# A change to a kernel

A Trainium2 kernel in Tile. Each change is traced through the code before it is run; then its result is given, and at the end why.

## The inputs

From the reference program:

~~~python
D_MODEL = 1024
BATCH = 1
SEQ = 512
DEPTH = 2
GRID_W = 64
CTX_LEN = 256
D_FF = 4 * D_MODEL
N_MOD = 6
MLA_HEADS = 8
QK_NOPE = 64
QK_ROPE = 32
QK_DIM = QK_NOPE + QK_ROPE
V_DIM = 64
MLA_WIDTH = MLA_HEADS * V_DIM
Q_LORA = 256
KV_LORA = 128
AXIS_DIM = QK_ROPE // 2
ROPE_THETA = 10000.0
Q_BLOCK = 128
SM_SCALE = 1.0 / math.sqrt(QK_DIM)
CONF_WIDTH = 256
CONF_K = 31
SC_WIDTH = 256
SC_K = 3
MIX_WIDTH = MLA_WIDTH + CONF_WIDTH + SC_WIDTH
Q_END = Q_LORA
KV_START = Q_END
KV_END = KV_START + KV_LORA
ROPE_END = KV_END + QK_ROPE
CONF_END = ROPE_END + 2 * CONF_WIDTH
IN_WIDTH = CONF_END + 3 * SC_WIDTH
EPS = 1e-6
DEPTH_2 = 1
HEAD_DIM = 64
ROPE_DIMS = HEAD_DIM // 4
ROPE_THETA_2 = 500000.0
NORM_EPS = 1e-6
NEG_INF = -1e30
NSA_HEADS = 8
NSA_KV_GROUPS = 2
NSA_Q_PER_KV = NSA_HEADS // NSA_KV_GROUPS
CMP_BLOCK = 32
CMP_STRIDE = 16
CMP_HIDDEN = 256
SLC_BLOCK = 64
SLC_TOPN = 16
FORCE_SCORE = 1e3
WIN = 512
NSA_QBLOCK = 64
DIL_PATTERNS = ((128, 1), (512, 4), (2048, 16))
def setup_inputs(seed=0):
    out = dict(first_inputs(seed))
    for name, value in second_inputs(seed + 1).items():
        if name != "x":
            out[name + "_2"] = value
    return out
def setup_inputs(seed=0):
    import zlib
    import numpy as np
    out = dict(_drawn_inputs(seed))
    spreads = {}
    factors = {'g_q': 4.124,
     'conf_dw_b': 3.534,
     'conf_ln_b': 4.733,
     'norm1_g_2': 4.546,
     'nsa_q_norm_2': 8.0,
     'nsa_k_norm_2': 8.0,
     'cmp_pe_k_2': 6.522,
     'dil_q_norm_2': 8.0,
     'dil_k_norm_2': 8.0,
     'cmp_pe_v_2': 6.922,
     'norm2_g_2': 8.0}
    for name, (base, spread) in spreads.items():
        noise = np.random.default_rng([zlib.crc32(name.encode()), seed]).standard_normal(out[name].shape)
        drawn = base * np.exp(spread * noise) if base else spread * noise
        out[name] = __import__('jax').numpy.asarray(drawn.astype(out[name].dtype))
    for name, factor in factors.items():
        out[name] = (out[name] * factor).astype(out[name].dtype)
    return out
~~~

## The kernel

This version passes the check below. Parts that the changes do not touch are left out, as marked.

~~~python
import numpy as np
import concourse.bass as bass
import concourse.tile as tile
from concourse import mybir
F32 = mybir.dt.float32
F32R = mybir.dt.float32r
BF16 = mybir.dt.bfloat16
AF = mybir.ActivationFunctionType
OP = mybir.AluOpType
AX = mybir.AxisListType
PSUM = bass.MemoryType.PSUM
D, S, SC, T = 1024, 512, 256, 768
NK = 8
EPS = 1e-6
SM = 96 ** -0.5
HD = 64 ** -0.5
NEG = -1e30
VSIZES = (("g_pre_mix", 8), ("g_post_mix", 8), ("g_pre_mlp", 8), ("g_post_mlp", 8), ("b_mod", 48),
          ("g_q", 2), ("g_kv", 1), ("conf_dw_b", 2), ("conf_ln_g", 2), ("conf_ln_b", 2), ("g_branch", 8),
          ("conf_dw_w", 62), ("sc_dw_w", 6))
VOFF = {}
_o = 0
for _l in range(2):
    for _n, _c in VSIZES:
        VOFF[_l, _n] = (_o, _c)
        _o += _c
for _n, _c in (("c", 16), ("norm1_g_2", 8), ("norm2_g_2", 8), ("hn", 10), ("pe", 32)):
    VOFF[_n] = (_o, _c)
    _o += _c
NV = _o
NG = 36
ALL = [(0, 512), (512, 768)]
LAT = [(256, 512), (512, 768)]
NRAW = 3
NWH = 3
NG2 = 32
NGA = 6
NCONV = 6
NOH = 2
TBW = 16
NTB = S // TBW
DIL_ORDER = (9, 8, 11, 10, 13, 12, 15, 14, 17, 16, 19, 18)
GATE_ORDER = tuple(20 + 2 * d + i for i in range(2) for d in range(8))
WIN_ORDER = (0, 1, 4, 5, 6, 7, 2, 3, 8, 9, 10, 11, 12, 13)
PEER_NS = 3620
ROUTE_NS = 800
SHARE = 3
def tiles_of(w):
    k, n = w.shape
    return w.reshape(k // 128, 128, n // 128, 128).transpose(2, 1, 0, 3)
def cols(a):
    return np.asarray(a, np.float32).reshape(-1, 128).T
def axial_tables():
    f = np.float32
    row = np.repeat(np.arange(8), 64).astype(f)
    col = np.tile(np.arange(64), 8).astype(f)
# ... lines 57 to 64 left out
    tq = np.concatenate([np.ones((64, T), f), c, s], 0)
    tk = np.concatenate([c, s, np.zeros((64, T), f)], 0)
    return tq, tk
def pack(inp):
    i = {k: np.asarray(v) for k, v in inp.items()}
    o = {}
    o["xT"] = i["x"][0].T.reshape(8, 128, S)
    o["cT"] = i["ctx"][0].T.reshape(8, 128, SC)
    vec = []
    for l in range(2):
        for n, c in VSIZES:
            a = i[n][l]
            if n in ("conf_dw_w", "sc_dw_w"):
                vec.append(a.T.reshape(2, 128, -1).transpose(1, 0, 2).reshape(128, -1))
            else:
                vec.append(cols(a))
    vec.append(np.stack([cols(i["c"][0]), cols(i["c_ctx"])], -1).reshape(128, 16))
    vec.append(cols(i["norm1_g_2"]))
    vec.append(cols(i["norm2_g_2"]))
    hn = [i["nsa_q_norm_2"][None], i["nsa_k_norm_2"], i["dil_q_norm_2"], i["dil_k_norm_2"]]
    vec.append(np.tile(np.concatenate(hn, 0).T, (2, 1)))
    for n in ("cmp_pe_k_2", "cmp_pe_v_2"):
        vec.append(i[n].reshape(2, 16, 64).transpose(0, 2, 1).reshape(128, 16))
    o["vec"] = np.concatenate(vec, 1)
    o["wmod"] = i["w_mod"].reshape(2, 2, 4, 128, 24, 256).transpose(0, 4, 1, 3, 2, 5)
    pr = np.array([(j // 16) * 16 + (j % 16 + 8) % 16 for j in range(32)])
    w = i["w_in"]
    z = np.zeros((2, D, 64), np.float32)
    kr = w[:, :, 384:416]
    sec = [w[:, :, 256:384], kr, kr[:, :, pr], z, w[:, :, 0:256]]
    a, g = w[:, :, 416:672], w[:, :, 672:928]
# ... lines 96 to 103 left out
    o["win"] = np.stack([tiles_of(w[l]) for l in range(2)])
    q = i["w_q_b"].reshape(2, 2, 128, 8, 96)
    q = np.concatenate([q, q[..., 64 + pr]], -1)
    o["wqb"] = q.reshape(2, 2, 128, 2, 4, 128).transpose(0, 3, 2, 4, 1, 5).reshape(2, 2, 128, 8, 128)
    kv = i["w_kv_b"].reshape(2, 128, 8, 128)
    o["wkb"] = np.concatenate([kv[..., :64], np.zeros((2, 128, 8, 64), np.float32)], -1)
    o["wvb"] = kv[..., 64:].reshape(2, 128, 512)
# ... lines 111 to 113 left out
    tq, tk = axial_tables()
# ... lines 115 to 127 left out
def rope2_tables(pos):
    f = np.float32
    inv = (f(500000.0) ** (-(np.arange(8, dtype=f) * f(2.0) / f(16)))).astype(f)
    ang = pos.astype(f)[None, :] * inv[:, None]
    n = len(pos)
    c = np.ones((64, n), f)
    s = np.zeros((64, n), f)
    c[0:8] = c[8:16] = np.cos(ang)
    s[0:8], s[8:16] = -np.sin(ang), np.sin(ang)
    return np.tile(c, (2, 1)), np.tile(s, (2, 1))
def pack2(i, o):
# ... lines 139 to 143 left out
    mg = w[:, 3608:5656]
# ... lines 145 to 186 left out
    iota = np.tile(np.arange(128), (128, 1))
# ... lines 188 to 195 left out
class K:
    def __init__(self, tc, a, out):
        self.tc, self.nc, self.a, self.out = tc, tc.nc, a, out
        self.es = __import__("contextlib").ExitStack()
        self.cp = self.es.enter_context(tc.tile_pool(name="cp", bufs=1))
        self.ps = self.es.enter_context(tc.tile_pool(name="ps", bufs=4, space=PSUM))
        self.wp = self.es.enter_context(tc.tile_pool(name="wp", bufs=3))
        self.s1 = self.es.enter_context(__import__("contextlib").ExitStack())
        self.sp = self.s1.enter_context(tc.tile_pool(name="sp", bufs=2))
        self.n = 0
        self.alt = False
    def nm(self, s):
        self.n += 1
        return f"{s}_{self.n}"
    def acc(self):
        return self.ps.tile([128, 1024], F32, tag="a", name=self.nm("a"), bufs=2)
    def acc1(self):
        return self.ps.tile([128, 512], F32, tag="b", name=self.nm("b"), bufs=4)
    def t(self, tag, shape, dt=F32, bufs=None, pool=None):
        if pool is None and 512 < shape[-1] <= T:
            return self.sp.tile([128, T], dt, tag="g", name=self.nm(tag), bufs=NG)[:, :shape[-1]]
        return (pool or self.sp).tile(shape, dt, tag=tag, name=self.nm(tag), bufs=bufs)
    def split(self, raw, shape):
        nc = self.nc
        hi = self.t("wh", shape, F32R, NWH, self.wp)
        lo = self.t("wl", shape, F32R, NWH, self.wp)
        nc.scalar.copy(hi, raw)
        nc.vector.tensor_tensor(lo, raw, hi, op=OP.subtract)
        return hi, lo
    def wunit(self, ap, shape=(128, 8, 128)):
        raw = self.t("raw", list(shape), F32, NRAW, self.wp)
        self.nc.sync.dma_start(out=raw, in_=ap)
        return self.split(raw, list(shape))
    def take(self, key, hold=False):
        if not self.ready:
            self.ready.append((self.plan[0][0], self.plan.popleft()[1]()))
        k, w = self.ready.popleft()
        assert k == key, (k, key)
        self.held += hold
        while self.plan and len(self.ready) + self.held + (not hold) < NWH:
            self.ready.append((self.plan[0][0], self.plan.popleft()[1]()))
        return w
    def plan_layer(self, l):
        a = self.a
        r = [(("win", l, j), a["win"][l, j]) for j in WIN_ORDER]
        r += [(("wv", l), a["wvb"][l], (128, 512)), (("wk", l), a["wkb"][l])]
        r += [(("wq", l, i), a["wqb"][l, i]) for i in range(2)]
        r += [(("wo", l, i, k), a["wo"][l, k]) for i in range(2) for k in range(8)]
        for g in range(8):
            r += [(("w1", l, 4 * g + u), a["w1"][l, 4 * g + u]) for u in range(4)]
            for i in range(2 if g == 7 else 1):
                r += [(("w2", l, g, dd), a["w2"][l, g, dd].rearrange("p k (e n) -> p (k e) n", n=128)) for dd in range(4)]
        self.plan.extend((x[0], lambda x=x: self.wunit(*x[1:])) for x in r)
    def mm3(self, outs, w, x, start, stop):
        nc = self.nc
        for xi, wi in ((0, 0), (1, 0), (0, 1)):
            for o, xx in zip(outs, x):
                nc.tensor.matmul(o, w[wi], xx[xi], start=start and xi == 0 and wi == 0, stop=stop and wi == 1)
    def rstd(self, mean_ps, n):
        nc = self.nc
        v = self.t("rs_v", [128, T])[:, :n]
        y = self.t("rs_y", [128, T])[:, :n]
        nc.scalar.activation(y, mean_ps, AF.Abs_reciprocal_sqrt, bias=self.eps)
        nc.scalar.activation(v, y, AF.Square)
        nc.vector.scalar_tensor_tensor(v, mean_ps, EPS, v, op0=OP.add, op1=OP.mult)
        nc.vector.scalar_tensor_tensor(y, v, 3.0, y, op0=OP.subtract, op1=OP.mult)
        return y
    def ones_mean(self, src, n, dim):
        p = self.acc1() if n <= 512 else self.acc()
        o = self.ones[dim]
        for a in range(0, n, 512):
            b = min(a + 512, n)
            self.nc.tensor.matmul(p[:, a:b], o, src[:, a:b], start=True, stop=True)
        return p[:, :n]
    def sumsq(self, chunks, n):
        acc = None
        for c in chunks:
            acc = self.sumsq_add(acc, c, n)
        return acc
    def sumsq_add(self, acc, c, n):
        nc = self.nc
        s = self.t("ssq" if acc is None else "sqt", [128, T])[:, :n]
        nc.scalar.activation(s, c, AF.Square)
        if acc is None:
            return s
        nc.vector.tensor_tensor(acc, acc, s, op=OP.add)
        return acc
    def setup(self):
        nc, a, cp = self.nc, self.a, self.cp
        self.vec = cp.tile([128, NV], F32, name="vec")
        nc.sync.dma_start(out=self.vec, in_=a["vec"])
        self.vecn = cp.tile([128, NV], F32, name="vecn")
        nc.vector.tensor_scalar(self.vecn, self.vec, -0.5, None, op0=OP.mult)
        cst = cp.tile([128, 258], F32, name="cst")
        nc.gpsimd.dma_start(out=cst, in_=a["cst"])
        self.eye = cst[:, 0:128]
        self.msel = cst[:, 256:258]
        self.sel = cp.tile([128, 128], F32R, name="sel")
        nc.vector.tensor_copy(self.sel, cst[:, 128:256])
        self.tq = self.sp.tile([128, T], F32, name="tq")
        nc.gpsimd.dma_start(out=self.tq, in_=a["tq"])
        self.ones = {}
        for d in (1024, 512, 256, 128):
            o = cp.tile([128, 128], F32, name=f"ones{d}")
            nc.gpsimd.memset(o, 1.0 / d)
            self.ones[d] = o
        self.eps = cp.tile([128, 1], F32, name="eps")
        nc.gpsimd.memset(self.eps, EPS)
        self.x = []
        for k in range(8):
            x = cp.tile([128, S], F32, name=f"x{k}")
            nc.sync.dma_start(out=x, in_=a["xT"][k])
            self.x.append(x)
        self.load_xc()
        o, _ = VOFF["c"]
        self.cs = cp.tile([128, 8, 32], F32, name="cs")
        nc.gpsimd.memset(self.cs, 0.0)
        nc.scalar.activation(self.cs[:, :, 0:2], self.vec[:, o:o + 16].rearrange("p (k s) -> p k s", s=2), AF.Silu)
    def load_xc(self):
        self.xc = []
        for i in range(0, 8, 3):
            t = self.t("xc", [128, T])
            for k in range(i, min(i + 3, 8)):
                c = t[:, (k - i) * SC:(k - i) * SC + SC]
                self.nc.sync.dma_start(out=c, in_=self.a["cT"][k])
                self.xc.append(c)
    def xa(self, k, c0, c1):
        return self.xc[k][:, c0:c1] if c1 <= SC else self.x[k][:, c0 - SC:c1 - SC]
    def pipe(self, tasks):
        live, now = [], 0
        end = object()
        def go(g):
            n = next(g, end)
            if n is not end:
                live.append((now + n, g))
# ... lines 331 to 338 left out
        while live:
            now = min(d for d, _ in live)
            due, live[:] = [x for x in live if x[0] <= now], [x for x in live if x[0] > now]
            for _, x in due:
                go(x)
    def adv(self, n=1000):
        while n and self.bg:
            if next(self.bg[0], self) is self:
                self.bg.popleft()
                return
            n -= 1
    def g(self, l, name):
        o, c = VOFF[(l, name)] if l is not None else VOFF[name]
        return self.vecn[:, o:o + c]
    def v(self, l, name):
        o, c = VOFF[(l, name)] if l is not None else VOFF[name]
        return self.vec[:, o:o + c]
    def mod_load(self, l, g):
        r = []
        for kh in range(2):
            w = self.t("mraw", [128, 4, 256], F32, 2, self.sp)
            self.nc.sync.dma_start(out=w, in_=self.a["wmod"][l, g, kh])
            r.append(w)
        return r
    def mod_group(self, l, g, ws):
        nc = self.nc
        p = self.acc1()
        for kh in range(2):
            for j in range(4):
                nc.tensor.matmul(p[32 * j:32 * j + 32, 0:256], self.cs[:, 4 * kh + j, :], ws[kh][:, j, :],
                                 start=kh == 0, stop=kh == 1, tile_position=(0, 32 * j))
        row = self.t("mrow", [128, 256], bufs=2)
        nc.scalar.copy(row, p[:, :256])
        q = p[:, 256:]
        for c in range(2):
            nc.tensor.transpose(q[:, c * 128:c * 128 + 128], row[:, c * 128:c * 128 + 128], self.eye)
        m = self.mod[l][:, 2 * g:2 * g + 2, :]
        nc.vector.tensor_reduce(m, q.rearrange("p (c j r) -> p c r j", c=2, j=4)[:, :, 0:2, :], axis=AX.X, op=OP.add)
        b = self.v(l, "b_mod")[:, 2 * g:2 * g + 2]
        nc.vector.tensor_tensor(m, m, b[:, :, None].to_broadcast([128, 2, 2]), op=OP.add)
    def mods(self, todo):
        def step(i):
            if self.mw is None:
                self.mw = todo[i], self.mod_load(*todo[i])
            assert self.mw[0] == todo[i]
            self.mod_group(*todo[i], self.mw[1])
            self.mw = (todo[i + 1], self.mod_load(*todo[i + 1])) if i + 1 < len(todo) else None
        return [lambda i=i: step(i) for i in range(len(todo))]
    def tick(self, upto=1000):
        if self.fq and self.nfq < upto:
            self.nfq += 1
            self.fq.popleft()()
    def mod_fold(self, l, j, gname, plus_one, k0, k1):
        r = self.cp.tile([128, k1 - k0, 2], F32, name=self.nm("mf"))
        g = self.g(l, gname)[:, k0:k1, None].to_broadcast([128, k1 - k0, 2])
        m = self.mod[l][:, 8 * j + k0:8 * j + k1, :]
        if plus_one:
            self.nc.vector.scalar_tensor_tensor(r, m, 1.0, g, op0=OP.add, op1=OP.mult)
        else:
            self.nc.vector.tensor_tensor(r, m, g, op=OP.mult)
        return r
    def fold(self, l, j, gname, plus_one, k):
        key = l, j, k // 2
        if key not in self.folds:
            self.folds[key] = self.mod_fold(l, j, gname, plus_one, k // 2 * 2, k // 2 * 2 + 2)
        return self.folds[key][:, k % 2]
    def hbuf(self):
        return (self.t("hh", [128, T], F32R), self.t("hl", [128, T], F32R))
    def pieces(self, r):
        return [(s, max(r[0], a), min(r[1], b)) for s, a, b in ((1, 0, SC), (0, SC, T)) if r[0] < b and r[1] > a]
    def prenorm(self, l, j, gname, mean, hs, rg):
        nc = self.nc
        x0, x1 = rg
        r = self.rstd(mean, x1 - x0)
        sh = self.mod[l][:, 8 * j:8 * j + 8, :]
        for k in range(8):
            gs = self.fold(l, j + 1, gname, True, k)
            t = self.t("pn_t", [128, T])
            for s, a, b in self.pieces(rg):
                hi, lo = hs[k][0][:, a:b], hs[k][1][:, a:b]
                u = t[:, a - x0:b - x0]
                nc.vector.scalar_tensor_tensor(u, self.xa(k, a, b), gs[:, s:s + 1], r[:, a - x0:b - x0], op0=OP.mult, op1=OP.mult)
                nc.scalar.activation(hi, u, AF.Identity, bias=sh[:, k, s:s + 1])
                nc.vector.scalar_tensor_tensor(lo, u, sh[:, k, s:s + 1], hi, op0=OP.add, op1=OP.subtract)
            yield
    def chain(self, l, j, gname, Y, ssq, nxt, hs, rg):
        nc = self.nc
        x0, x1 = rg
        w = x1 - x0
        r = self.rstd(self.ones_mean(ssq, w, 1024), w)
        mean = None
# ... lines 430 to 440 left out
        else:
            self.mean[rg] = mean
    def meansq_x(self, p, k, rg):
        nc = self.nc
        x0, x1 = rg
        w = x1 - x0
        s = self.t("sqt", [128, T])[:, :w]
        if k == 0:
            p = self.acc1()[:, :w]
        for _, a, b in self.pieces(rg):
            nc.scalar.activation(s[:, a - x0:b - x0], self.xa(k, a, b), AF.Square)
        nc.tensor.matmul(p, self.ones[1024], s, start=k == 0, stop=k == 7)
        return p
    def lin(self, ap, hs, R, w=None, ks=None):
        if w is None:
            w = self.wunit(ap)
        self.alt = not self.alt
        if self.alt:
            p = self.acc()
            outs = [p[:, 512 * i:512 * i + x1 - x0] for i, (x0, x1) in enumerate(R)]
        else:
            outs = [self.acc1()[:, :x1 - x0] for x0, x1 in R]
        nk = len(hs)
        for n, k in enumerate(ks or range(nk)):
            self.mm3(outs, (w[0][:, k, :], w[1][:, k, :]),
                     [(hs[k][0][:, x0:x1], hs[k][1][:, x0:x1]) for x0, x1 in R], n == 0, n == nk - 1)
        return outs
    def unit(self, u, hs, R):
        for p, (x0, x1) in zip(self.lin(None, hs, R, self.take(u[0])), R):
            u[1](p, x0, x1)
    def stagger(self, units, hs, stages, n, upto):
        ws = []
        for i, u in enumerate(units):
            ws.append(self.take(u[0], i + 1 < len(units)))
        for i, stage in enumerate(stages):
            for j, rg in stage:
                units[j][1](self.lin(None, hs, [rg], ws[j])[0], *rg)
                self.adv(n)
                self.tick(upto)
            if i + 1 < len(stages):
                self.adv()
        self.held -= len(units) - 1
    def to_hilo(self, src, n, dst=None):
        hi, lo = dst or (self.t("hi", [128, T], F32R)[:, :n], self.t("lo", [128, T], F32R)[:, :n])
        self.nc.scalar.copy(hi, src)
        self.nc.vector.tensor_tensor(lo, src, hi, op=OP.subtract)
        return hi, lo
    def normed_hilo(self, c, r, g, n, dst=None):
        t = self.t("pn_t", [128, T])[:, :n]
        self.nc.vector.scalar_tensor_tensor(t, c, g, r, op0=OP.mult, op1=OP.mult)
        return self.to_hilo(t, n, dst)
    def layer(self, l, hs):
        nc, a = self.nc, self.a
        last = l == 1
        RS = LAT if last else ALL
        R = [(SC, T)] if last else ALL
        c0 = R[0][0]
        n = T - c0
        C = slice(c0, T)
        streams = [p for rg in R for p in ([(0, SC, T)] if last else [(1, 0, SC), (0, SC, T)])][:1 if last else 2]
        gb = self.g(l, "g_branch")
        ms = [None] * 8
        U, CV, sgs = [], [], {}
        wc = self.v(l, "conf_dw_w")
        bc = self.v(l, "conf_dw_b")
        def conf_g(j):
            sg = sgs[j] = self.t("sg", [128, T])
            return ("win", l, 4 + 2 * j), lambda p, x0, x1: nc.scalar.activation(sg[:, x0:x1], p, AF.Sigmoid)
        def conf_a(j):
            u = self.t("cu", [128, T + 60], bufs=2)
            for e in (slice(0, 15), slice(SC + 15, SC + 45), slice(T + 45, T + 60)):
                nc.gpsimd.memset(u[:, e], 0.0)
            U.append(u)
            CV.append(self.t("cv", [128, T]))
            sg = sgs.pop(j)
            def out(p, x0, x1):
                for s, b, e in self.pieces((x0, x1)):
                    o = 15 if s else 45
                    nc.vector.tensor_tensor(u[:, b + o:e + o], p[:, b - x0:e - x0], sg[:, b:e], op=OP.mult)
            return ("win", l, 5 + 2 * j), out
        todo = [(tap, j) for j in range(2) for tap in range(31)]
        def conv(m):
            for tap, j in todo[:m]:
                wt = wc[:, j * 31 + tap:j * 31 + tap + 1]
                for s, x0, x1 in streams:
                    o0 = tap + (0 if s else 30)
                    src = U[j][:, x0 + o0:x1 + o0]
                    if tap == 0:
                        nc.vector.tensor_scalar(CV[j][:, x0:x1], src, wt, bc[:, j:j + 1], op0=OP.mult, op1=OP.add)
                    else:
                        nc.vector.scalar_tensor_tensor(CV[j][:, x0:x1], src, wt, CV[j][:, x0:x1], op0=OP.mult, op1=OP.add)
            del todo[:m]
# ... lines 533 to 550 left out
        def branch_norm(src, sq, k0):
            r = self.rstd(self.ones_mean(sq, n, 256), n)
            for k in range(2):
                ms[k0 + k] = self.hbuf()
                self.normed_hilo(src[k][:, C], r, gb[:, k0 + k:k0 + k + 1], n, [m[:, C] for m in ms[k0 + k]])
        SCV = []
        ws = self.v(l, "sc_dw_w")
        def sc_c(j):
            cg = sgs[j] = self.t("sg", [128, T])
            self.unit((("win", l, 8 + 3 * j), lambda p, x0, x1: nc.scalar.copy(cg[:, x0:x1], p)), hs, R)
            conv(NCONV)
        def sc_h(j):
# ... lines 563 to 566 left out
            def out(p, x0, x1):
                for s, b, e in self.pieces((x0, x1)):
                    o = 1 if s else 3
                    nc.vector.tensor_tensor(u[:, b + o:e + o], p[:, b - x0:e - x0], cg[:, b:e], op=OP.mult)
            self.unit((("win", l, 9 + 3 * j), out), hs, R)
            cv = self.t("scv", [128, T])
            for tap in range(3):
                wt = ws[:, j * 3 + tap:j * 3 + tap + 1]
                for s, x0, x1 in streams:
# ... lines 576 to 579 left out
                    else:
                        nc.vector.scalar_tensor_tensor(cv[:, x0:x1], src, wt, cv[:, x0:x1], op0=OP.mult, op1=OP.add)
            SCV.append(cv)
            conv(NCONV // 2)
        def sc_b(j):
            cv = SCV[j]
            self.unit((("win", l, 10 + 3 * j), lambda p, x0, x1: nc.vector.tensor_tensor(cv[:, x0:x1], p, cv[:, x0:x1], op=OP.mult)), hs, R)
            conv(NCONV)
        def sc_norm():
            sq = self.sumsq([c[:, C] for c in SCV], n)
            yield 2
            branch_norm(SCV, sq, 6)
        ckv, qh, KT, QT, V = [], [], [], {}, []
        kv = {}
        def kv_u():
            z = kv["z"] = self.t("zkv", [128, T])
            return ("win", l, 0), lambda p, x0, x1: nc.scalar.copy(z[:, x0:x1], p)
        def kr_u():
            tk = self.t("tk", [128, T])
            nc.gpsimd.dma_start(out=tk, in_=a["tk"])
            t = kv["r"] = self.t("zkv", [128, T])
            return ("win", l, 1), lambda p, x0, x1: nc.vector.tensor_tensor(t[:, x0:x1], p, tk[:, x0:x1], op=OP.mult)
        def kv_norm():
            sq = self.sumsq_add(None, kv["z"], T)
            yield 1
            r = self.rstd(self.ones_mean(sq, T, 128), T)
            ckv.extend(self.normed_hilo(kv["z"], r, self.g(l, "g_kv"), T))
        def kr_rows():
            kr = self.to_hilo(kv["r"], T)
            yield 1
            for i in range(4):
                KT.append((self.t("kh", [128, T], F32R), self.t("kl", [128, T], F32R)))
            for x0, x1 in ALL:
                p = self.acc1()[:, :x1 - x0]
                for i in range(2):
                    nc.tensor.matmul(p, self.sel, kr[i][:, x0:x1], start=i == 0, stop=i == 1)
                h, lo = KT[0]
                nc.scalar.copy(h[64:128, x0:x1], p[64:128])
# ... lines 618 to 622 left out
        def q_unit(j):
            z = self.t("zq", [128, T])
            self.unit((("win", l, 2 + j), lambda p, x0, x1: nc.scalar.copy(z[:, x0:x1], p)), hs, R)
            zq.append(z[:, C])
            conv(NCONV)
            if j == 1:
                sq = self.sumsq(zq, n)
                yield 1
                r = self.rstd(self.ones_mean(sq, n, 256), n)
                gq = self.g(l, "g_q")
                for i in range(2):
                    b = self.hbuf()
                    self.normed_hilo(zq[i], r, gq[:, i:i + 1], n, [x[:, C] for x in b])
                    qh.append(b)
        wt = {}
        def v_load():
            wt["v"] = self.take(("wv", l))
            for _ in range(4):
                V.append(self.t("V", [128, T]).rearrange("p (c v) -> p c v", c=6))
        def v_unit(c):
            p = self.acc1()
            cs = slice(c * 128, c * 128 + 128)
            self.mm3([p], (ckv[0][:, cs], ckv[1][:, cs]), [wt["v"]], True, True)
            for i in range(4):
                (nc.vector.tensor_copy if i % 2 else nc.scalar.copy)(V[i][:, c, :], p[:, i * 128:i * 128 + 128])
        def k_head(h):
            kh, kl = KT[h % 4]
            if h == 0:
                wt["k"] = self.take(("wk", l), True)
            w = wt["k"]
            if h == 7:
                self.held -= 1
            for x0, x1 in ALL:
                p = self.acc1()[:, :x1 - x0]
                self.mm3([p], (w[0][:, h, :], w[1][:, h, :]), [(ckv[0][:, x0:x1], ckv[1][:, x0:x1])], True, True)
                nc.scalar.copy(kh[0:64, x0:x1], p[0:64])
                nc.vector.tensor_tensor(kl[0:64, x0:x1], p[0:64], kh[0:64, x0:x1], op=OP.subtract)
        def q_head(h):
            if h % 4 == 0:
# ... lines 662 to 675 left out
        def att(i, c):
# ... lines 677 to 685 left out
            for e in range(2):
# ... lines 687 to 693 left out
                P = self.t("P", [128, T])[:, :nk]
# ... lines 695 to 699 left out
            PT = []
# ... lines 701 to 724 left out
        def att_norm(rg):
            x0, x1 = rg
            r = self.rstd(self.ones_mean(sqa[rg], x1 - x0, 512), x1 - x0)
            for k in range(4):
                if ms[k] is None:
                    ms[k] = self.hbuf()
                self.normed_hilo(ATT[k][:, x0:x1], r, gb[:, k:k + 1], x1 - x0, [m[:, x0:x1] for m in ms[k]])
        Y, sq = [], {}
        def wo_unit(i, k):
            rg = RS[i]
            x0, x1 = rg
            if i == 0:
                Y.append(self.t("y", [128, T]))
            p = self.lin(None, ms, [rg], self.take(("wo", l, i, k)), [4, 5, 6, 7, 0, 1, 2, 3])
            nc.scalar.copy(Y[k][:, x0:x1], p[0])
            sq[rg] = self.sumsq_add(sq.get(rg), Y[k][:, x0:x1], x1 - x0)
        def post(rg):
            self.bg.append(self.chain(l, 2, "g_post_mix", Y, sq[rg], (l, 3, "g_pre_mlp"), ms, rg))
        L = lambda f, *x: lambda: f(*x)
        U1 = lambda f, j: lambda: self.unit(f(j), hs, R)
        CV1 = L(conv, NCONV)
        tick = L(self.tick, 36 if last else 16)
        def nop():
            pass
        if last:
            b, m, c = (512, T), (256, 512), (0, 256)
            stages = [[(j, b) for j in range(3)], [(j, m) for j in range(3)], [(0, c), (1, c)]]
            self.stagger([kv_u(), kr_u(), conf_g(0)], hs, stages, 6, 28)
        else:
            self.stagger([kv_u(), kr_u(), conf_g(0)], hs, [[(j, rg) for j in range(3)] for rg in ALL], 3, 0)
        tasks = [kv_norm, kr_rows, U1(conf_a, 0), tick, U1(conf_g, 1), CV1, U1(conf_a, 1), CV1, tick, L(q_unit, 0), L(q_unit, 1), tick]
        for j in range(2):
            tasks += [L(sc_c, j), L(sc_h, j), tick, L(sc_b, j), tick]
        tasks += [v_load] + [L(v_unit, c) for c in range(6)]
        tasks += [L(k_head, 0), L(q_head, 0), L(k_head, 1), L(q_head, 1)]
        side = {(0, 3): sc_norm, (2, 3): conf_norm, (3, 5): L(att_norm, RS[0])}
        for i in range(4):
            proj = [L(f, 2 * i + 2 + e) for e in range(2) for f in (k_head, q_head)] if i < 3 else [nop] * 4
            for c in range(2, 6) if last else range(6):
                tasks += [L(att, i, c), proj[c - 2] if c > 1 else nop, L(conv, 3), side.get((i, c), tick)]
        tasks += [nop, nop, nop, nop]
        tasks += [L(wo_unit, 0, k) for k in range(4)]
        tasks += [L(att_norm, RS[1])]
        tasks += [L(wo_unit, 0, k) for k in range(4, 8)]
        self.pipe(tasks)
        while self.nfq < (36 if last else 16):
            self.tick()
        if not last:
            self.load_xc()
        post(RS[0])
        for k in range(8):
# ... lines 776 to 779 left out
        hs = ms
        Y2 = [self.t("y", [128, T]) for _ in range(8)]
        sq2 = {}
        def w1_unit(u):
            hl = self.hbuf()
            def out(p, x0, x1):
                t = self.t("pn_t", [128, T])
                nc.vector.tensor_scalar(t[:, x0:x1], p, 0.0, None, op0=OP.max)
                nc.vector.tensor_tensor(t[:, x0:x1], t[:, x0:x1], p, op=OP.mult)
                self.to_hilo(t[:, x0:x1], x1 - x0, [h[:, x0:x1] for h in hl])
            hid.append(hl)
            return ("w1", l, u), out
# ... lines 792 to 827 left out
    def g2(self, tag="g2", w=S, dt=F32):
        return self.p2.tile([128, S], dt, tag="g2", name=self.nm(tag), bufs=self.ng2)[:, :w]
    def hilo2(self, src, w=S):
        hi, lo = self.g2("hi", w, F32R), self.g2("lo", w, F32R)
        self.nc.scalar.copy(hi, src)
        self.nc.vector.tensor_tensor(lo, src, hi, op=OP.subtract)
        return hi, lo
    def rstd2(self, mean_ps, n):
        nc = self.nc
        v, y = self.g2("rv", n), self.g2("ry", n)
        nc.scalar.activation(y, mean_ps, AF.Abs_reciprocal_sqrt, bias=self.eps)
        nc.scalar.activation(v, y, AF.Square)
        nc.vector.scalar_tensor_tensor(v, mean_ps, EPS, v, op0=OP.add, op1=OP.mult)
        nc.vector.scalar_tensor_tensor(y, v, 3.0, y, op0=OP.subtract, op1=OP.mult)
        return y
    def norm2(self, gname, X, mean):
        nc = self.nc
        g = self.g(None, gname)
        hs = [[self.hp.tile([128, S], F32R, tag="hs", name=self.nm("hs"), bufs=16) for _ in range(2)] for _ in range(8)]
        for (x0, x1), m in mean.items():
# ... lines 848 to 855 left out
    def lin2(self, ap, hs, shape=(128, 8, 128)):
        w = self.wunit(ap, shape)
        p = self.acc1()
        nk = len(hs)
        for k in range(nk):
            self.mm3([p], (w[0][:, k, :], w[1][:, k, :]), [hs[k]], k == 0, k == nk - 1)
        return p
    def cc(self, n):
        a, b = C2OFF[n]
        return self.c2[:, a:b]
    def padq(self, z, es=(0, 1)):
        nc = self.nc
        r = []
        for e in es:
            a, b = slice(64 * e, 64 * e + 64), slice(64 - 64 * e, 128 - 64 * e)
            hi, lo = self.g2("qhi", S, F32R), self.g2("qlo", S, F32R)
            for x in (hi, lo):
                nc.gpsimd.memset(x[b].bitcast(F32), 0.0)
            nc.scalar.copy(hi[a], z[a])
            nc.vector.tensor_tensor(lo[a], z[a], hi[a], op=OP.subtract)
            r.append((hi, lo))
        return r
    def plan_block2(self):
        a = self.a
        wv = [(("wv2", i, j), a["wv2"][i, j], (128, 4, 256)) for i in range(4) for j in range(2)]
        r = wv[:2] + [(("win2", j), a["win2"][j]) for j in (6, 7)] + [(("wg2",), a["wg2"])] + wv[2:]
        r += [(("win2", j), a["win2"][j]) for j in (4, 5, 0, 1, 2, 3) + DIL_ORDER + GATE_ORDER]
        r += [(("wup", 0, d), a["wup"][d, :, 0:4], (128, 4, 128)) for d in range(8)]
        r += [(("wup", 1, d), a["wup"][d, :, 4:6], (128, 2, 128)) for d in range(8)]
        r += [(("wo2", d), a["wo2"][d]) for d in range(8)]
        self.plan.extend((x[0], lambda x=x: self.wunit(*x[1:])) for x in r)
    def lin2k(self, key, hs, wide=False):
        w = self.take(key)
        p = self.acc()[:, :S] if wide else self.acc1()
        nk = len(hs)
        for k in range(nk):
            self.mm3([p], (w[0][:, k, :], w[1][:, k, :]), [hs[k]], k == 0, k == nk - 1)
        return p
    def block2(self):
        nc, a = self.nc, self.a
        X = self.x
        L = lambda f, *x: lambda: f(*x)
        self.plan_block2()
        dp = self.s2.enter_context(self.tc.tile_pool(name="db", bufs=1, space=bass.MemoryType.DRAM))
        self.c2 = self.p2.tile([128, NC2], F32, name="c2")
        nc.gpsimd.dma_start(out=self.c2, in_=a["cst2"][:, :NC2])
        hs = self.norm2("norm1_g_2", X, {(x0 - SC, x1 - SC): m for (x0, x1), m in self.mean.items()})
        Z = {}
        o_hn, _ = VOFF["hn"]
        def rope_unit(j, gi, done):
            self.alt = not self.alt
            src = self.lin2k(("win2", j), hs, self.alt)
            yield from rope_stages(src, gi, S, "c", "s", done)
# ... lines 909 to 925 left out
        def keep(name):
            def done(z):
                Z[name] = z
            return done
        def split(name):
            def done(z):
                Z[name] = self.hilo2(z)
            return done
        def spill(name):
            def done(z):
                Z[name] = dp.tile([128, S], F32, name=f"sp_{name}")
                nc.gpsimd.dma_start(out=Z[name], in_=z)
            return done
        V = [self.p2.tile([128, 1024], F32, name=f"V2_{c}") for c in range(4)]
        gate = []
        def gates():
            p = self.lin2k(("wg2",), hs)
            z = self.g2("z")
            nc.scalar.activation(z[0:32], p[0:32], AF.Sigmoid)
            yield 1
            p = self.acc1()
            for c in range(4):
                nc.tensor.transpose(p[:, 32 * c:32 * c + 32], z[0:32, c * 128:c * 128 + 128], self.eye[0:32, 0:32])
            g = self.p2.tile([128, 4, 24], F32, name="gate")
            nc.vector.tensor_copy(g, p[:, :128].rearrange("p (c n) -> p c n", c=4)[:, :, 0:24])
            gate.extend(g[:, c] for c in range(4))
        vw = []
        def v_unit(part, c):
            if c == 0:
                vw[:] = [self.take(("wv2", part, 0), True), self.take(("wv2", part, 1))]
            p = self.acc1()[:, :256]
            cs = slice(c * 128, c * 128 + 128)
            for k in range(8):
                w = vw[k // 4]
                self.mm3([p], (hs[k][0][:, cs], hs[k][1][:, cs]), [(w[0][:, k % 4, :], w[1][:, k % 4, :])], k == 0, k == 7)
            (nc.scalar.copy if c % 2 else nc.vector.tensor_copy)(V[c][:, part * 256:part * 256 + 256], p)
            if c == 3:
                self.held -= 1
        o_pe, _ = VOFF["pe"]
# ... lines 965 to 978 left out
        def cmp_load():
            w = self.t("P2", [128, 4, 256], F32, 4, self.p2)
            l4, n = divmod(cmp.get("n", 0), 2)
            cmp["n"] = 2 * l4 + n + 1
            nc.sync.dma_start(out=w.rearrange("p l n -> p (l n)"), in_=a["cw1" + "kv"[n]][l4])
            return w
# ... lines 985 to 1001 left out
        def cmp_out():
# ... lines 1003 to 1009 left out
            for n in "kv":
                t = self.p2.tile([128, 2, 64], F32, name="cw2" + n)
                nc.sync.dma_start(out=t, in_=a["cw2" + n])
                w2.append(t)
            vcb = cmp["v"] = self.p2.tile([128, 2, 4, 64], F32, name="vcb")
            nc.gpsimd.memset(vcb, 0.0)
            kcb = cmp["k"] = self.p2.tile([128, 64], F32, name="kcb")
# ... lines 1017 to 1032 left out
            def done(kc):
                for g in range(2):
                    nc.vector.tensor_copy(kcb[64 * g:64 * g + 64, 32 * g:32 * g + 32], kc[64 * g:64 * g + 64, :])
            yield from rope_stages(p[:, 0:32], 1, 32, "c2", "s2", done)
        PCT = [self.g2("pct") for _ in range(2)]
# ... lines 1038 to 1068 left out
        def pad(i):
            QZ[i] = self.padq(Z.pop(("q", i)))
        def transposes(blocks, eng):
            p = self.acc1()
            for j, src in enumerate(blocks):
                nc.tensor.transpose(p[:, j * 128:j * 128 + 128], src, self.eye)
            n = 128 * len(blocks)
            dst = self.g2("pt", n)
            eng(dst, p[:, :n])
            return [dst[:, j * 128:j * 128 + 128] for j in range(len(blocks))]
        def out(key, qb, Y, tag):
            if qb % 2 == 0:
                po[key] = self.acc1()[:, :256]
            return po[key][:, qb % 2 * 128:qb % 2 * 128 + 128]
        def out_copy(key, qb, Y):
            if qb % 2:
                if key not in Y:
                    Y[key] = self.g2("y")
                nc.scalar.copy(Y[key][:, qb * 128 - 128:qb * 128 + 128], po.pop(key))
        def nsa(i, qb):
# ... lines 1089 to 1093 left out
            for g in range(2):
# ... lines 1095 to 1101 left out
                P = self.t("P2", [128, 4, 256], bufs=4, pool=self.p2).rearrange("p (b c) k -> p b (c k)", b=2)
# ... lines 1103 to 1113 left out
            PT = []
# ... lines 1115 to 1128 left out
        eyer = self.p2.tile([128, 128], F32R, name="eyer")
        nc.vector.tensor_copy(eyer, self.eye)
        m12 = self.p2.tile([128, 2, 512], F32R, name="m12")
        raw = self.t("P2", [128, 4, 256], bufs=4, pool=self.p2).rearrange("p b k -> p (b k)")
        nc.gpsimd.dma_start(out=raw, in_=a["cst2"][:, NC2:NC2 + 1024])
        nc.scalar.copy(m12.rearrange("p b k -> p (b k)"), raw)
        QD, KD = {}, {}
        def dil_k(jp, g):
            z = self.g2("z")
            nc.sync.dma_start(out=z, in_=Z["dk", jp, g])
            KD[jp, g] = self.hilo2(z)
# ... lines 1140 to 1155 left out
        def dil(jp, qb):
# ... lines 1157 to 1162 left out
            PB = self.acc1().rearrange("p (e k) -> p e k", e=2)
# ... lines 1164 to 1169 left out
            for e in range(2):
# ... lines 1171 to 1178 left out
                P = self.t("P2", [128, 4, 256], bufs=4, pool=self.p2).rearrange("p (b c) k -> p b (c k)", b=2)
# ... lines 1180 to 1188 left out
            PT = []
# ... lines 1190 to 1205 left out
        def merge_gate(j):
            t = self.g2("mg")
            nc.scalar.copy(t, self.lin2k(("win2", 20 + j), hs))
            spill(f"mg{j}")(t)
        def merge_load(j):
            t = self.g2("mg")
            nc.sync.dma_start(out=t, in_=Z[f"mg{j}"])
            nc.scalar.activation(t, t, AF.Sigmoid)
            return t
        M, YH = [], []
        def up(i, d):
            p = self.lin2k(("wup", i, d), YH[:4] if i == 0 else YH[4:])
            if i == 0:
                nc.vector.tensor_tensor(M[d], M[d], p, op=OP.mult)
            else:
                nc.vector.tensor_tensor(s1[d], s1[d], p, op=OP.mult)
                nc.vector.tensor_tensor(M[d], M[d], s1[d], op=OP.add)
                M[d] = self.hilo2(M[d])
        def nop():
            pass
# ... lines 1226 to 1283 left out
    def peer(self, hs):
        nc, a = self.nc, self.a
        X = self.x
        iota = self.p2.tile([128, 128], F32, name="iota")
        i0, i1 = C2OFF["iota"]
        nc.gpsimd.dma_start(out=iota, in_=a["cst2"][:, i0:i1])
        skr = self.p2.tile([128, 256], F32, name="skr")
        nc.sync.dma_start(out=skr, in_=a["skb"])
        sk = (self.p2.tile([128, 256], F32R, name="skh"), self.p2.tile([128, 256], F32R, name="skl"))
        nc.scalar.copy(sk[0], skr)
        nc.vector.tensor_tensor(sk[1], skr, sk[0], op=OP.subtract)
        dp = self.es.enter_context(self.tc.tile_pool(name="dp", bufs=1, space=bass.MemoryType.DRAM))
        G = dp.tile([NTB, 128, 128, TBW], F32, name="G")
        rg = self.es.enter_context(self.tc.tile_pool(name="rg", bufs=1))
        fr = self.es.enter_context(__import__("contextlib").ExitStack())
        rt = fr.enter_context(self.tc.tile_pool(name="rt", bufs=1))
        SCO = {}
# ... lines 1301 to 1313 left out
        ET = [rt.tile([128, S], F32, name=n) for n in ("e1T", "e2T", "gT")]
        GT = [rt.tile([128, S], F32R, name=n) for n in ("ghT", "glT")]
        U32 = mybir.dt.uint32
        CNT = [16 // (i + 1) for i in range(16)]
        OFF = [sum(CNT[:i]) for i in range(16)]
        NCD = sum(CNT)
        def top16(vo, io, src, w):
            s2 = self.t("mr", [128, 128], bufs=2, pool=rt)[:, :w]
            nc.vector.max(vo[:, 0:8], src)
            nc.vector.max_index(io[:, 0:8], vo[:, 0:8], src)
            nc.vector.match_replace(out=s2, in_to_replace=vo[:, 0:8], in_values=src, imm_value=-3e38)
            nc.vector.max(vo[:, 8:16], s2)
            nc.vector.max_index(io[:, 8:16], vo[:, 8:16], s2)
# ... lines 1327 to 1389 left out
        def weights(tb, share):
            gst = self.t("gst", [128, 128, TBW], bufs=2, pool=rt)
            for t8 in range(0, TBW, 4):
                t0 = tb * TBW + t8
                A, B = (self.t(n, [128, 4, 128], F32R, NOH, rt) for n in ("ohA", "ohB"))
                W = self.t("ohW", [128, 4, 2, 128], F32R, NOH, rt)
# ... lines 1396 to 1434 left out
        def up(e, ahead):
            p = self.lin2(a["pu"][e], hs)
            ga = self.t("ga", [128, S], bufs=NGA, pool=rg)
            nc.scalar.activation(ga, p, AF.Gelu_apprx_tanh)
            if ahead:
                GA[e] = dp.tile([128, S], F32, name=f"GA{e}")
                nc.sync.dma_start(out=GA[e], in_=ga)
            return ga
        GA = {}
        todo = [8 * g + e for g in list(range(2, 16, 2)) + list(range(1, 16, 2)) + [0] for e in range(8)]
# ... lines 1445 to 1451 left out
        rb = self.es.enter_context(self.tc.tile_pool(name="rb", bufs=1))
        for g in range(16):
# ... lines 1454 to 1470 left out
            for d in range(8):
                p = self.lin2(a["pv"][g, d], hid)
                nc.vector.tensor_tensor(X[d], X[d], p, op=OP.add)
    def build(self, upto=None):
        nc = self.nc
        deque = __import__("collections").deque
        self.setup()
        self.fq, self.bg, self.mw, self.nfq = deque(), deque(), None, 0
        self.plan, self.ready, self.held = deque(), deque(), 0
        self.folds, self.mean = {}, {}
        self.plan_layer(0)
        self.plan_layer(1)
        self.mod = [self.cp.tile([128, 48, 2], F32, name=f"mod{l}") for l in range(2)]
        hs = [self.hbuf() for _ in range(8)]
        mean = {}
        for rg in ALL:
            for k in range(8):
                mean[rg] = self.meansq_x(mean.get(rg), k, rg)
        for f in self.mods([(0, g) for g in (0, 4, 1, 5, 2, 6, 3, 7)]):
            f()
        for _ in self.prenorm(0, 0, "g_pre_mix", mean[ALL[0]], hs, ALL[0]):
            pass
        self.bg.append(self.prenorm(0, 0, "g_pre_mix", mean[ALL[1]], hs, ALL[1]))
        self.fq.extend(self.mods([(0, g) for g in range(8, 24)] + [(1, g) for g in range(24)]))
        hs = self.layer(0, hs)
        if upto != "l0":
            self.layer(1, hs)
        self.s1.close()
        if upto in (None, "b2"):
            self.hp = self.es.enter_context(self.tc.tile_pool(name="hp", bufs=1))
            s2 = self.s2 = self.es.enter_context(__import__("contextlib").ExitStack())
            self.p2 = s2.enter_context(self.tc.tile_pool(name="p2", bufs=1))
# ... lines 1503 to 1505 left out
        if upto is None:
            self.p2 = self.es.enter_context(self.tc.tile_pool(name="p3", bufs=1))
            self.ng2 = 4
            self.peer(hs)
        for k in range(8):
            nc.sync.dma_start(out=self.out[k], in_=self.x[k])
        self.es.close()
def kernel(**inputs):
# ... lines 1514 to 1518 left out
    for n, a in packed.items():
        arrays[f"in_{n}_dram"] = a
        aps[n] = nc.dram_tensor(f"in_{n}_dram", a.shape, mybir.dt.from_np(a.dtype), kind="ExternalInput").ap()
    out = nc.dram_tensor("out_0_dram", (8, 128, S), F32, kind="ExternalOutput").ap()
# ... lines 1523 to 1528 left out
~~~

## The check

Each version is built for the chip and then run in the instruction-level simulator with its race detector on. The run must end, and the outputs must be finite and agree with the reference within bounds. A version can fail by a data race, a semaphore race, a deadlock, NaN or inf, wrong values, a read of memory that it has not written, or a refusal by the build. The simulator fills memory that was never written with NaN and refuses most reads of bytes that still belong to an earlier tile. Tile gives a tile its slot at its first write; tiles of one tag take their slots in the order in which the code first writes them, while other ready work may be reordered; a deadlock over slots is found when the kernel is built.

## Change 1, to the kernel above

~~~diff
--- before.py
+++ after.py
@@ -28,7 +28,7 @@
     VOFF[_n] = (_o, _c)
     _o += _c
 NV = _o
-NG = 36
+NG = 38
 ALL = [(0, 512), (512, 768)]
 LAT = [(256, 512), (512, 768)]
 NRAW = 3
@@ -86,7 +86,7 @@
     for n in ("cmp_pe_k_2", "cmp_pe_v_2"):
         vec.append(i[n].reshape(2, 16, 64).transpose(0, 2, 1).reshape(128, 16))
     o["vec"] = np.concatenate(vec, 1)
-    o["wmod"] = i["w_mod"].reshape(2, 2, 4, 128, 24, 256).transpose(0, 4, 1, 3, 2, 5)
+    o["wmod"] = i["w_mod"].reshape(2, 8, 128, 24, 256).transpose(0, 3, 2, 1, 4)
     pr = np.array([(j // 16) * 16 + (j % 16 + 8) % 16 for j in range(32)])
     w = i["w_in"]
     z = np.zeros((2, D, 64), np.float32)
@@ -301,12 +301,10 @@
             self.ones[d] = o
         self.eps = cp.tile([128, 1], F32, name="eps")
         nc.gpsimd.memset(self.eps, EPS)
-        self.x = []
+        self.load_xc()
+        self.x = [cp.tile([128, S], F32, name=f"x{k}") for k in range(8)]
         for k in range(8):
-            x = cp.tile([128, S], F32, name=f"x{k}")
-            nc.sync.dma_start(out=x, in_=a["xT"][k])
-            self.x.append(x)
-        self.load_xc()
+            nc.sync.dma_start(out=self.x[k][:, :256], in_=a["xT"][k, :, :256])
         o, _ = VOFF["c"]
         self.cs = cp.tile([128, 8, 32], F32, name="cs")
         nc.gpsimd.memset(self.cs, 0.0)
@@ -355,18 +353,18 @@
         return self.vec[:, o:o + c]
     def mod_load(self, l, g):
         r = []
-        for kh in range(2):
-            w = self.t("mraw", [128, 4, 256], F32, 2, self.sp)
-            self.nc.sync.dma_start(out=w, in_=self.a["wmod"][l, g, kh])
-            r.append(w)
+        for k in range(0, 8, 3):
+            n = min(3, 8 - k)
+            w = self.t("mraw", [128, T])[:, :256 * n].rearrange("p (k n) -> p k n", n=256)
+            self.nc.sync.dma_start(out=w, in_=self.a["wmod"][l, g, :, k:k + n])
+            r += [w[:, j] for j in range(n)]
         return r
     def mod_group(self, l, g, ws):
         nc = self.nc
         p = self.acc1()
-        for kh in range(2):
-            for j in range(4):
-                nc.tensor.matmul(p[32 * j:32 * j + 32, 0:256], self.cs[:, 4 * kh + j, :], ws[kh][:, j, :],
-                                 start=kh == 0, stop=kh == 1, tile_position=(0, 32 * j))
+        for k in range(8):
+            j = 32 * (k % 4)
+            nc.tensor.matmul(p[j:j + 32, 0:256], self.cs[:, k, :], ws[k], start=k < 4, stop=k >= 4, tile_position=(0, j))
         row = self.t("mrow", [128, 256], bufs=2)
         nc.scalar.copy(row, p[:, :256])
         q = p[:, 256:]
@@ -378,11 +376,9 @@
         nc.vector.tensor_tensor(m, m, b[:, :, None].to_broadcast([128, 2, 2]), op=OP.add)
     def mods(self, todo):
         def step(i):
-            if self.mw is None:
-                self.mw = todo[i], self.mod_load(*todo[i])
-            assert self.mw[0] == todo[i]
-            self.mod_group(*todo[i], self.mw[1])
-            self.mw = (todo[i + 1], self.mod_load(*todo[i + 1])) if i + 1 < len(todo) else None
+            ws = self.mw or self.mod_load(*todo[i])
+            self.mod_group(*todo[i], ws)
+            self.mw = self.mod_load(*todo[i + 1]) if i + 1 < len(todo) else None
         return [lambda i=i: step(i) for i in range(len(todo))]
     def tick(self, upto=1000):
         if self.fq and self.nfq < upto:
@@ -480,6 +476,30 @@
             if i + 1 < len(stages):
                 self.adv()
         self.held -= len(units) - 1
+    def start(self, units, hs):
+        rg = ALL[0]
+        self.feed(0)
+        ws = [self.take(u[0], i < 2) for i, u in enumerate(units)]
+        p = self.acc()
+        ps = [p[:, :512], p[:, 512:], self.acc()[:, :512]]
+        for i in range(4):
+            if i < 3:
+                self.feed(i + 1)
+            else:
+                mean = None
+                for k in range(8):
+                    mean = self.meansq_x(mean, k, ALL[1])
+                self.bg.append(self.prenorm(0, 0, "g_pre_mix", mean, hs, ALL[1]))
+            for p, w in zip(ps, ws):
+                for k in (2 * i, 2 * i + 1):
+                    self.mm3([p], (w[0][:, k, :], w[1][:, k, :]), [[h[:, :512] for h in hs[k]]], k == 0, k == 7)
+            if i == 3:
+                self.adv()
+        for u, p in zip(units, ps):
+            u[1](p, *rg)
+        for u, w in zip(units, ws):
+            u[1](self.lin(None, hs, [ALL[1]], w)[0], *ALL[1])
+        self.held -= 2
     def to_hilo(self, src, n, dst=None):
         hi, lo = dst or (self.t("hi", [128, T], F32R)[:, :n], self.t("lo", [128, T], F32R)[:, :n])
         self.nc.scalar.copy(hi, src)
@@ -751,7 +771,7 @@
             stages = [[(j, b) for j in range(3)], [(j, m) for j in range(3)], [(0, c), (1, c)]]
             self.stagger([kv_u(), kr_u(), conf_g(0)], hs, stages, 6, 28)
         else:
-            self.stagger([kv_u(), kr_u(), conf_g(0)], hs, [[(j, rg) for j in range(3)] for rg in ALL], 3, 0)
+            self.start([kv_u(), kr_u(), conf_g(0)], hs)
         tasks = [kv_norm, kr_rows, U1(conf_a, 0), tick, U1(conf_g, 1), CV1, U1(conf_a, 1), CV1, tick, L(q_unit, 0), L(q_unit, 1), tick]
         for j in range(2):
             tasks += [L(sc_c, j), L(sc_h, j), tick, L(sc_b, j), tick]
@@ -1482,15 +1502,22 @@
         self.plan_layer(1)
         self.mod = [self.cp.tile([128, 48, 2], F32, name=f"mod{l}") for l in range(2)]
         hs = [self.hbuf() for _ in range(8)]
-        mean = {}
-        for rg in ALL:
-            for k in range(8):
-                mean[rg] = self.meansq_x(mean.get(rg), k, rg)
-        for f in self.mods([(0, g) for g in (0, 4, 1, 5, 2, 6, 3, 7)]):
-            f()
-        for _ in self.prenorm(0, 0, "g_pre_mix", mean[ALL[0]], hs, ALL[0]):
-            pass
-        self.bg.append(self.prenorm(0, 0, "g_pre_mix", mean[ALL[1]], hs, ALL[1]))
+        mean = None
+        for k in range(8):
+            mean = self.meansq_x(mean, k, ALL[0])
+        ws = {g: self.mod_load(0, g) for g in (0, 4)}
+        norm = self.prenorm(0, 0, "g_pre_mix", mean, hs, ALL[0])
+        def feed(i):
+            if i < 3:
+                ws.update((g, self.mod_load(0, g)) for g in (i + 1, i + 5))
+            else:
+                for k in range(8):
+                    nc.sync.dma_start(out=self.x[k][:, 256:], in_=self.a["xT"][k, :, 256:])
+            for g in (i, 4 + i):
+                self.mod_group(0, g, ws.pop(g))
+            next(norm)
+            next(norm)
+        self.feed = feed
         self.fq.extend(self.mods([(0, g) for g in range(8, 24)] + [(1, g) for g in range(24)]))
         hs = self.layer(0, hs)
         if upto != "l0":
~~~

### Trace

1. The diff, hunk by hunk.
- `NG` 36 → 38: slots of tag "g" in pool `sp`, 3072 bytes each.
- `wmod` repacked to (2, 24, 128, 8, 256).
- `setup`: `load_xc` first; only `x[k][:, :256]` is loaded.
- `mod_load`: tag "mraw" (2 × 4096 bytes) goes; three [128, T] tiles of tag "g" per group.
- `mod_group`: one loop over eight k.
- `mods`: `self.mw` holds only the weights, and its assert goes.
- `start`: new; two `acc()` tiles, three held weight units, `feed`.
- `layer`: `start` replaces `stagger` in layer 0.
- `build`: `feed` closure; groups 0 to 7 interleaved with the norm; second halves of x loaded there.

2. `wmod`. Does the index match? The old split was k = 4·kh + j with rows of 128; the new one is `reshape(2, 8, 128, 24, 256)`, then axes (l, g, row, k, col). `[l, g, :, k:k + n]` is [128, n, 256], the shape of `w`. The trips are k = 0 (n = 3), 3 (n = 3) and 6 (n = 2), giving eight entries in `r`. This closes.

3. `mod_group`. At k = 0: `j` = 0, start. At k = 3: `j` = 96, start. At k = 4: `j` = 0, no start, stop. At k = 7: `j` = 96, stop. The order is the old kh, j order. The Trainium skill's PSUM page gives a zero region as bank × quadrant, so each 32-row group clears only its own bits. `self.cs[:, k, :]` equals the old `4 * kh + j`.

4. x halves. Does anything read `x[:, 256:]` before its load? `meansq_x` over (0, 512) has pieces (0, 256) from `xc` and (256, 512), which is `x[k][:, 0:256]`. `feed(3)` issues the second halves. `start` calls feed(0), then feed(1), feed(2), feed(3) at i = 0, 1, 2, and reads `ALL[1]` at i = 3. Written first.

5. `feed` and the mods. feed(0) loads 1 and 5, runs groups 0 and 4, then steps k = 0 and 1. Group 0 writes columns 0 and 1 (shift); group 4 writes 8 and 9, which `fold(0, 1, ..., k = 0)` reads. feed(2) loads 3 and 7 and runs 2 and 6. feed(3) pops 3 and 7 and steps k = 6 and 7. Every `ws` key exists. `adv()` at i = 3 finishes the norm over `ALL[1]` before `lin` reads columns 512 to 768.

6. `start` on PSUM. `ps` is two one-bank halves of one `acc()` and half of the other; tag "a" has `bufs=2`, so both slots are held. `feed` and `meansq_x` use `acc1()` only. A third `acc()` may come in `lin`, after `u[1](p, *rg)` has read the first. Each accumulation has its own bank, with start at k == 0. No cycle appears.

7. Weights. `take` with hold for i < 2 gives held = 2 and a third unheld unit, as `stagger` gave for three units; the keys 0, 1, 4 follow `WIN_ORDER`, and `self.held -= 2` restores the count.

8. `mods`. `self.mw` starts as None and only the single `fq` list uses it; step i leaves the weights of i + 1. Order holds without the assert.

9. SBUF: +2 × 3072 against −2 × 4096 bytes, so the pool shrinks by 2048 bytes.

10. Slots of "g". Is 38 enough? A prefetched group holds three slots from one tick to the next, and two were added. The startup is loose: at feed(2), 3 `xc`, 1 `tk`, 1 `y`, about 12 mod tiles and 8 to 12 of `hs`, below 38.
At `sc_c(1)`: hs 16, ckv 2, KT 8, CV 2, qh 4, scv 1, sg 1 = 34, and 3 of `mw` make 37. That fits.
The attention peak cannot be formed; `att` and `q_head` are partly left out.

11. The feed-forward part of layer 0. `hs = ms` is 16 tiles, needed while w1 groups remain. `load_xc()` after the pipe makes 3 `xc` tiles; layer 1 starts from the context too, so they appear to live through this part. `Y2` is 8 tiles. The plan has four w1 units and then four w2 units per group, so a full `hid` is 4 × 2 = 8.
In the last w1 unit of a middle group, `pn_t` is live while `hi` and `lo` are first written: 16 + 3 + 8 + 6 + 1 + 2 = 36, exactly the old `NG`, when the mod weights had their own tag.

12. With the change, `mw` is loaded throughout that part: layer 0's pipe runs 16 steps of 40, and step 16 left group (1, 0) in three slots. Then 36 + 3 = 39 against 38. `lo` gets no slot until something is released.

13. Can those three be released first? Their readers are the matmuls of the next `mod_group`, which need an `acc1()` tile but no later "g" tile. If the next tick follows the w1 unit directly, its matmuls may run and free three slots, since its own next `mod_load` comes after `lo` in tag order.
If w2 units that use `acc1()` stand between, they cannot finish without the `hid` that is blocked, and tag "b" is first written in code order, so `mod_group` cannot pass them. That is a cycle: `lo` waits for the mod tiles, these for a PSUM tile behind w2, and w2 for `lo`.
Where the ticks of this part stand is in lines left out, as are the w2 units, so the cycle is probable from the count but not shown by a printed line.

14. Remaining place: layer 1 uses `LAT` and after its start no longer updates the context, so the 3 `xc` tiles drop out there: 33 + 3 = 36, inside 38.

15. Weighing. Data, indices, accumulation flags and written-before-read all close. The one open fault is the slot count: three slots are held where two were added, and the printed tiles of layer 0's feed-forward part already fill the old 36. The forecast is a slot deadlock found at build, with real doubt because the placement of the ticks is unseen. If it passes, that step is the riskiest and the tick directly after w1 is what closes it.

Verdict before the run: it deadlocks (chance of passing: 44 in 100).

### Result

The version deadlocked.

~~~text
DeadlockException: Deadlock detected!
Tile su_1664_9985 (needed by I-9986, InstMemset from kernel.py::586) is waiting for a slot of tag 'su' of pool 'sp' (bufs=1); all of that tag's slots are held by su_1639_9823.
Tile wh_1010_5483 (needed by I-5485, InstTensorCopy from kernel.py::222) is waiting for a slot of tag 'wh' of pool 'wp' (bufs=3); all of that tag's slots are held by wh_1004_5422, wh_984_5268, wh_998_5357.
Tile hl_996_5354 (needed by I-5414, InstTensorTensor from kernel.py::506) is waiting for a slot of tag 'g' of pool 'sp' (bufs=38); all of that tag's slots are held by hh_363_2147, hh_366_2153, hh_579_3121, hh_582_3127, hh_674_3545, hh_677_3551, hh_680_3557, hh_683_3563, hh_954_5087, hh_968_5176, hh_981_5264, hh_995_5353, hl_364_2148, hl_367_2154, hl_580_3122, hl_583_3128, hl_675_3546, hl_678_3552, hl_681_3558, hl_684_3564, hl_955_5088, hl_969_5177, hl_982_5265, mraw_992_5347, mraw_993_5349, mraw_994_5351, pn_t_1001_5410, xc_751_3923, xc_752_3927, xc_753_3931, y_832_4364, y_833_4365, y_834_4366 [cut]
Tile raw_1029_5666 (needed by I-5667, InstDMACopy from kernel.py::227) is waiting for a slot of tag 'raw' of pool 'wp' (bufs=3); all of that tag's slots are held by raw_1009_5481, raw_1015_5542, raw_1021_5603.
Tile a_1014_5515 (needed by I-5516, InstMatmult from kernel.py::253) is waiting for a slot of tag 'a' of pool 'ps' (bufs=2); all of that tag's slots are held by a_1000_5361, a_1008_5454.
Tile b_1018_5548 (needed by I-5550, InstMatmult from kernel.py::253) is waiting for a slot of tag 'b' of pool 'ps' (bufs=4); all of that tag's slots are held by b_1006_5426, b_1007_5427, b_1012_5487, b_1013_5488.
If the tiles on a line above must be live at the same time, raise bufs= for their tag or give some of them another tag.
  line 1550, in kernel: with tile.TileContext(nc) as tc:
~~~

## Trying a fix

Steps 11 to 13 found this: `hl_996_5354` is the `lo` that gets no slot of tag "g". The printed, cut list has 12 `hh`, 11 `hl`, 3 `mraw`, 3 `xc`, `pn_t_1001_5410`; eight `y` make 38, so 39 are needed.

~~~diff
--- before.py
+++ after.py
@@ -356,5 +356,6 @@
         for k in range(0, 8, 3):
             n = min(3, 8 - k)
-            w = self.t("mraw", [128, T])[:, :256 * n].rearrange("p (k n) -> p k n", n=256)
+            own = k == 6 and (l > 0 or g > 7)
+            w = self.t("mraw", [128, 512 if own else T], bufs=1)[:, :256 * n].rearrange("p (k n) -> p k n", n=256)
             self.nc.sync.dma_start(out=w, in_=self.a["wmod"][l, g, :, k:k + n])
             r += [w[:, j] for j in range(n)]
~~~

From group (0, 8) on, the two-row piece gets its own tag, so the failing point needs 36 + 2 = 38 slots. In pool `sp`, tags "g" and "mraw" take 38 × 3072 + 2048 bytes, equal to 36 × 3072 + 8192 before change 1. One slot of "mraw" suffices because each load follows the preceding `mod_group`; the eight startup groups stay in "g". The remaining doubt is the left-out layer 1 attention and the new startup code, whose values have not yet been checked. Chance of passing: 85 in 100.

The patched version passed the check.

The run confirms that the build finds slots for every tile and that the simulated values are right; the patched version was not run on a chip. The patch cures the fault for the check and keeps the new layout and startup. It gives up some overlap: with `bufs=1`, the next ticked group's last piece cannot load until the previous one's matmuls have read theirs. The forecast's doubt about layer 1 rested on left-out lines.

## Why change 1 failed

The rule, from the message and the stated build behaviour, is that tiles of one tag get slots in code order, and a slot comes back only when the readers of its tile have run. Width chooses the tag here: `t` sends every tile wider than 512 and up to `T` to "g" when no pool is given. Before the change, the mod weights were [128, 4, 256] tiles with the last dimension 256, and `mod_load` also passed `self.sp` as the pool; either keeps a tile out of "g", so they kept two slots of their own and could not crowd the hidden tiles.

The readers that would free the mod slots need an `acc1()` tile of tag "b", which was full. Its waiting tiles likely belong to w2 units, which need the blocked hidden tile; the w2 lines are left out.

On a chip. The build stops while the instructions are being ordered, so no program exists and nothing reaches a chip.

The trace in hindsight. The forecast was right, and steps 11 to 13 decided it. Step 11's "four w2 units per group" is false for the last group: the plan says `range(2 if g == 7 else 1)`, so group 7 has eight; the count is unaffected.

The result settles the doubt of step 13: the tick did not free the slots in time. Steps 11, 13 and 14 rested on left-out lines for the ticks, the w2 units and the layer 1 context. The attention peak that step 10 left open is not where the message stops, and the patched version builds with it.

To carry over. When a prefetch buffer that stays live between steps moves from its own tag into a shared one, recount the shared tag at its fullest point with every prefetched tile added. Then check whether the reader that frees those tiles sits behind the blocked work in another tag's order.
